# A change to a kernel

A Trainium2 kernel in raw Bass. Each change is traced through the code before it is run; then its result is given, and at the end why.

## The inputs

From the reference program:

~~~python
D_MODEL = 1024
BATCH = 1
SEQ = 2048
DEPTH = 1
ATTN_HEADS = 8
ATTN_KV_HEADS = 2
ATTN_HEAD_DIM = 64
ATTN_GROUP = ATTN_HEADS // ATTN_KV_HEADS
WINDOW = 128
ATTN_BLOCK = 128
ROT_DIM = ATTN_HEAD_DIM // 4
ROPE_THETA = 500000.0
ATTN_Q_WIDTH = ATTN_HEADS * ATTN_HEAD_DIM
ATTN_KV_WIDTH = ATTN_KV_HEADS * ATTN_HEAD_DIM
DN_HEADS = 4
DN_KEY_DIM = 128
DN_VAL_DIM = 128
DN_CONV = 4
DN_CHUNK = 64
DN_K_WIDTH = DN_HEADS * DN_KEY_DIM
DN_V_WIDTH = DN_HEADS * DN_VAL_DIM
DN_CONV_DIM = 2 * DN_K_WIDTH + DN_V_WIDTH
MIX_WIDTH = ATTN_Q_WIDTH + DN_V_WIDTH
FFN_HIDDEN = ((-(-8 * D_MODEL // 3) + 255) // 256) * 256
NORM_EPS = 1e-6
IN_SPLIT_SIZES = (ATTN_Q_WIDTH, ATTN_KV_WIDTH, ATTN_KV_WIDTH, DN_CONV_DIM,
                  DN_HEADS, DN_HEADS, DN_V_WIDTH, D_MODEL, D_MODEL)
IN_WIDTH = sum(IN_SPLIT_SIZES)
kernel_name = "hybrid_swa_sink_gdn_swiglu_adaln"
F32 = jnp.float32
_drawn_inputs = setup_inputs
def setup_inputs(seed: int = 0) -> dict:
    key = jax.random.key(seed)
    ks = jax.random.split(key, 24)
    D = D_MODEL
    def nrm(k, shape, fan_in):
        return jax.random.normal(k, shape, F32) * (fan_in ** -0.5)
    def gain(k, shape):
        return 1.0 + 0.02 * jax.random.normal(k, shape, F32)
    x = jax.random.normal(ks[0], (BATCH, SEQ, D), F32)
    c = jax.random.normal(ks[1], (BATCH, D), F32)
    offset = jax.random.randint(ks[2], (BATCH, 1), 0, 4096, dtype=jnp.int32)
    positions = offset + jnp.arange(SEQ, dtype=jnp.int32)[None, :]
    dt = jnp.exp(jax.random.uniform(ks[13], (DEPTH, DN_HEADS), F32,
                                    jnp.log(0.001), jnp.log(0.1)))
    return {
        "x": x,
        "c": c,
        "positions": positions,
        "ada_w": nrm(ks[3], (DEPTH, D, 6 * D), D),
        "ada_b": 0.01 * jax.random.normal(ks[4], (DEPTH, 6 * D), F32),
        "norm1_g": gain(ks[5], (DEPTH, D)),
        "w_in": nrm(ks[6], (DEPTH, D, IN_WIDTH), D),
        "conv_w": nrm(ks[7], (DEPTH, DN_CONV, 1, DN_CONV_DIM), DN_CONV),
        "q_norm_g": gain(ks[8], (DEPTH, ATTN_HEAD_DIM)),
        "k_norm_g": gain(ks[9], (DEPTH, ATTN_HEAD_DIM)),
        "sinks": 0.5 * jax.random.normal(ks[10], (DEPTH, ATTN_HEADS), F32),
        "a_log": jnp.log(jax.random.uniform(ks[11], (DEPTH, DN_HEADS), F32, 1.0, 16.0)),
        "dt_bias": dt + jnp.log(-jnp.expm1(-dt)),
        "dn_norm_g": gain(ks[12], (DEPTH, DN_VAL_DIM)),
        "w_branch": nrm(ks[14], (DEPTH, MIX_WIDTH, D), ATTN_Q_WIDTH),
        "w_out": nrm(ks[15], (DEPTH, D, D), D),
        "norm2_g": gain(ks[16], (DEPTH, D)),
        "w_gate_up": nrm(ks[17], (DEPTH, D, 2 * FFN_HIDDEN), D),
        "w_down": nrm(ks[18], (DEPTH, FFN_HIDDEN, D), FFN_HIDDEN),
    }
def setup_inputs(seed=0):
    import zlib
    import numpy as np
    out = dict(_drawn_inputs(seed))
    spreads = {}
    factors = {'ada_b': 3.852,
     'norm1_g': 6.297,
     'q_norm_g': 36.043,
     'k_norm_g': 33.046,
     'sinks': 200.0,
     'dn_norm_g': 22.564,
     'norm2_g': 15.323}
    for name, (base, spread) in spreads.items():
        noise = np.random.default_rng([zlib.crc32(name.encode()), seed]).standard_normal(out[name].shape)
        drawn = base * np.exp(spread * noise) if base else spread * noise
        out[name] = __import__('jax').numpy.asarray(drawn.astype(out[name].dtype))
    for name, factor in factors.items():
        out[name] = (out[name] * factor).astype(out[name].dtype)
    return out
~~~

## The kernel

This version passes the check below. Parts that the changes do not touch are left out, as marked.

~~~python
import concourse.bass as bass
from concourse import mybir
import numpy as np
P = 128
D = 1024
SEQ = 2048
HEADS, KV_HEADS, HEAD_DIM = 8, 2, 64
GROUP = HEADS // KV_HEADS
ROT = HEAD_DIM // 4
THETA = 500000.0
DN_HEADS, DN_DIM, TAPS = 4, 128, 4
FFN = 2816
EPS = 1e-6
KD = D // P
BLK = 512
NB = SEQ // BLK
NT = BLK // P
QKW = (HEADS + KV_HEADS) * HEAD_DIM
ATW = QKW + KV_HEADS * HEAD_DIM
DNT = 3 * DN_HEADS
NFT = FFN // P
FFN_GROUPS = ((0, 8), (8, 8), (16, 6))
HALO = TAPS - 1
PAIRS = tuple(i + GROUP * a for i in range(GROUP) for a in range(KV_HEADS))
# ... lines 25 to 30 stand in the diff
C_GA = C_Z + DN_HEADS * DN_DIM
C_GD = C_GA + D
U_BA = 0
U_DN = U_BA + 1
# ... lines 35 to 37 left out
U_BRANCH = U_GATE + 2 * KD
U_OUT = U_BRANCH + KD
U_FFN = U_OUT + 8
U_PER = U_FFN + 2 * NFT + 8 * len(FFN_GROUPS)
RING = 3
assert U_PER % RING == 0 and U_PER == 123
UW = 1024
J_BA = 0
J_DN = J_BA + 2
# ... lines 47 to 52 left out
J_PER = J_FFN + 2 * NFT + 8 * len(FFN_GROUPS)
# ... lines 54 to 60 left out
def u_ba(b):
    return U_BA + 2 if b else U_BA
def j_ba(b):
    return J_BA + 2 if b else J_BA
# ... lines 65 to 72 left out
    for first, count in FFN_GROUPS:
# ... lines 74 to 91 left out
        for _, count in FFN_GROUPS:
# ... lines 93 to 98 left out
def last_uses():
    found, j, halves = [], 0, 0
    for _, kind in UNITS:
# ... lines 102 to 104 left out
        else:
            j += 1 if kind == "bank" else 2
            found.append(("full", j))
# ... lines 108 to 117 stand in the diff
        self.sem, self.per, self.before = sem, per, before
# ... lines 119 to 125 stand in the diff
    size = {fp32: 4, fp32r: 4, i8: 1, i32: 4}
    top = [start]
    def at(name, shape, dt, offset):
        t = nc.alloc_sbuf_tensor_at(name, shape, dt, offset=offset)
        return t, offset + -(-int(np.prod(shape[1:])) * size[dt] // 32) * 32
    def sb(name, shape, dt=fp32):
        t, top[0] = at(name, shape, dt, top[0])
        return t
# ... lines 134 to 137 left out
    h_hi, o = at("h_hi", [P, KD, BLK], fp32r, zone1)
    h_lo, top[0] = at("h_lo", [P, KD, BLK], fp32r, o)
    zone2 = top[0]
    gates, top[0] = at("gates", [P, 2 * KD, BLK], fp32, zone2)
    h2_hi, o = at("h2_hi", [P, KD, BLK], fp32r, zone2)
    h2_lo, o = at("h2_lo", [P, KD, BLK], fp32r, o)
    ada_buf = [at(f"ada_buf{k}", [P, KD, 512], fp32, zone2 + k * KD * 512 * 4)[0] for k in range(2)]
# ... lines 145 to 149 left out
    hid_lo, top[0] = at("hid_lo", [P, 8, BLK], fp32r, o)
# ... lines 151 to 160 left out
    oA_lo, top[0] = at("oA_lo", [P, 4, BLK], fp32r, o)
    x1, o = at("x1", [P, KD, BLK], fp32, place_v)
    ada_buf += [at(f"ada_buf{2 + k}", [P, KD, 512], fp32, zone4 + k * KD * 512 * 4)[0] for k in range(2)]
    z_act = sb("z_act", [P, NT, DN_HEADS * DN_DIM])
# ... lines 165 to 170 stand in the diff
    place_d = zone5 + 18432
    place_s = zone5 + 22528
# ... lines 173 to 184 left out
    t_sq, _ = at("t_sq", [P, 2 * DN_HEADS, P], fp32, place_s)
# ... lines 186 to 193 left out
    t_o, mix_end = at("t_o", HW, fp32, place_o)
    nt_c, o = at("nt_c", [NBASE * NC, BASE, BASE], fp32, zone5 + 6144)
# ... lines 196 to 202 stand in the diff
    hs = []
    for k in range(2):
# ... lines 205 to 216 left out
    top[0] = max(mix_end, o)
    ident = sb("ident", [P, P])
    tri = sb("tri", [P, P])
# ... lines 220 to 225 stand in the diff
    cosb = sb("cosb", [P, SEQ // P, ROT // 2])
    sinb = sb("sinb", [P, SEQ // P, ROT // 2])
    taps = sb("taps", [P, DNT, TAPS])
    mod_a = sb("mod_a", [P, 2, KD])
    mod_b = sb("mod_b", [P, 2, KD])
    mod_g = sb("mod_g", [P, 2, KD])
    nrm_g = sb("nrm_g", [P, 2, KD])
# ... lines 233 to 238 left out
    neg_first = sb("neg_first", [P, 1])
# ... lines 240 to 245 stand in the diff
    al = sb("al", [P, DN_HEADS])
    snk = sb("snk", [P, HEADS])
    TH = [P, NT, DN_HEADS]
    g_e, g_b, g_nb, g_a, g_y, g_l, g_c, g_r, g_g, g_egc, g_dl, g_ed, g_ngc, g_negc, g_br, g_nbr, g_qe = [
# ... lines 250 to 262 left out
    turn, o = at("turn", [P, NPOS, ROT // 2], fp32, o)
# ... lines 264 to 267 left out
    gb = nc.alloc_psum_tensor("gb", [P, 4 * 512], fp32)
    mb = nc.alloc_psum_tensor("mb", [P, 4 * 512], fp32)
    def bank(j):
        return gb[:, (j % 4) * 512:(j % 4) * 512 + 512]
    def pair(j):
        return gb[:, (j % 4) * 512:(j % 4) * 512 + 1024].rearrange("p (t n) -> p t n", t=NT)
# ... lines 274 to 281 stand in the diff
        return mb[:, 0:1024].rearrange("p (b w n) -> p b w n", b=2, w=4)[:, :, 2 * old:2 * old + 2, :]
# ... lines 283 to 296 left out
    def sig(name, per, before=0):
        return Signal(nc.alloc_semaphore(name), per, before)
    w_loaded = [sig(f"w_loaded{s}", 16 * U_PER // RING) for s in range(RING)]
    w_high = sig("w_high", U_PER)
    w_ready = sig("w_ready", U_PER, RING)
    full = sig("full", J_PER, J_PER)
    half_done = sig("half_done", HALVES, HALVES)
    a_evac, v_evac = nc.alloc_semaphore("a_evac"), nc.alloc_semaphore("v_evac")
    conv_done = sig("conv_done", DNT)
    silu_done = sig("silu_done", DNT, 2)
    n_sq, n_scaled, n_high, n_ready = [sig(f"n_{s}", 2 * KD, KD) for s in ("sq", "scaled", "high", "ready")]
# ... lines 308 to 311 left out
    x1_out, x1_done = sig("x1_out", KD), sig("x1_done", KD)
    stored = sig("stored", 64, 64)
# ... lines 314 to 319 stand in the diff
    maxed, exped, probs_ready = [sig(s, 2 * NT) for s in ("maxed", "exped", "probs_ready")]
    probs_turned, probsT_ready = sig("probs_turned", 2 * NT), sig("probsT_ready", 2 * NT)
    attn_out, attn_saved = sig("attn_out", NT), sig("attn_saved", NT)
    tok_turned, d_sq, d_ssq, d_root, vr_ready, kd_ready, masked, gram, decays, f_ready, q_decayed = [
        sig(s, NT) for s in ("tok_turned", "d_sq", "d_ssq", "d_root", "vr_ready", "kd_ready", "masked", "gram", "decays",
                             "f_ready", "q_decayed")]
# ... lines 326 to 333 left out
        sig(s, NT) for s in ("x_prod", "x_ready", "y_prod", "t_merged", "ks_prod", "r_ready", "x2_prod", "x2_ready",
                             "up_prod", "u_merged")]
    z_prod, v_ready, kv_prod, s_ready = (sig("z_prod", NT), sig("v_ready", NT), sig("kv_prod", NT), sig("s_ready", NT, 1))
    o_sq, o_ssq, o_rstd, o_ready, o_turned, dn_saved = [
        sig(s, NT) for s in ("o_sq", "o_ssq", "o_rstd", "o_ready", "o_turned", "dn_saved")]
# ... lines 339 to 352 stand in the diff
    def wait_alone(eng, signal, value):
# ... lines 354 to 357 left out
    with nc.Block() as block:
        @block.sync
        def _(sp):
            for s in (w_ready, full, half_done, silu_done, stored, s_ready):
                sp.sem_inc(s.sem, s.before)
            sp.dma_start(cs[:], cond).then_inc(cond_in, 16)
            sp.dma_start(cbias[:], ada_bc).then_inc(cond_in, 16)
# ... lines 365 to 400 stand in the diff
                    sp.wait_ge(n_scaled.sem, n_scaled.at(0, KD))
                load_piece(turn)
            for dst, src in ((gains, qkg), (taps, conv_w), (dng, dn_g)):
                sp.dma_start(dst[:], src).then_inc(consts_in, 16)
            for dst, src in ((snk, sinks), (al, a_log), (dtb, dt_bias)):
                sp.dma_start(dst[:, :], src.to_broadcast([P, src.shape[1]])).then_inc(consts_in, 16)
            def clear_images():
                sp.wait_ge(pool_set, 1)
# ... lines 409 to 451 left out
            for b in range(NB):
                for u in range(U_PER):
# ... lines 454 to 484 left out
                    if b < LAST and u in (U_BRANCH + 3, U_BRANCH + 4):
                        if u == U_BRANCH + 3:
                            sp.wait_ge(kv_prod.sem, kv_prod.at(b, NT))
                        for k in (0, 2):
                            part = slice(4 * (u - U_BRANCH - 3) + k, 4 * (u - U_BRANCH - 3) + k + 2)
                            sp.dma_start(xs[:, part, :], x_t[b + 1, :, part, :]).then_inc(x_loaded.sem, 16)
# ... lines 491 to 496 left out
        def _(pool):
            pool.memset(tri[:, :], 1.0)
            pool.memset(gtm[:, :], 1.0)
            pool.memset(ones[:, :], 1.0)
            pool.memset(ident[:, :], 1.0)
# ... lines 502 to 507 stand in the diff
            pool.memset(state[:, :, :], 0.0)
# ... lines 509 to 518 left out
            pool.drain().then_inc(pool_set, 1)
# ... lines 520 to 552 left out
        def _(act):
# ... lines 554 to 561 left out
            def split(b, u):
                s = u % RING
                if b * U_PER + u >= NB * U_PER:
                    return
                act.wait_ge(w_loaded[s].sem, b * w_loaded[s].per + 16 * (u // RING + 1))
                unit_used(b, u - RING)
                act.activation(w_hi[s][:, :], w_raw[s][:, :], ACT.Copy).then_inc(w_high.sem, 1)
# ... lines 569 to 574 left out
            def norm_high(b, which, mod, k, hi):
                act.wait_ge(n_scaled.sem, n_scaled.at(b, KD * which + k + 1))
                act.activation(hi[:, k, :], nf[:, k % 2, :], ACT.Identity, bias=mod_b[:, mod, k:k + 1]
                               ).then_inc(n_high.sem, 1)
            def store_tiles(b, c):
                part = slice(2 * c, 2 * c + 2)
                act.wait_ge(x1_done.sem, x1_done.at(b, 2 * c + 2))
                act.dma_start(out_t[b, :, part, :], x1[:, part, :]).then_inc(stored.sem, 16)
# ... lines 583 to 598 stand in the diff
                act.activation(sinb[:, :, :], ang_r[:, :, :], ACT.Sin).then_inc(sin_done, 1)
                act.wait_ge(ang_done, 2)
                act.activation(cosb[:, :, :], ang[:, :, :], ACT.Sin).then_inc(sin_done, 1)
                act.wait_ge(consts_in, 16 * N_CONSTS)
                act.activation(nea[:, :], al[:, :], ACT.Exp).then_inc(nea_exp, 1)
            def channel_out(b, c):
                act.wait_ge(full.sem, full.at(b, j_dn(b, c) + 1))
                act.activation(qkv[:, c, HALO:], bank(j_dn(b, c)), ACT.Copy).then_inc(a_evac, 1)
            for b in range(NB):
# ... lines 608 to 614 stand in the diff
                    if c == 8:
# ... lines 616 to 624 left out
                    if c == 3:
# ... lines 626 to 629 left out
                        act.activation(g_c[:, :, :], g_l[:, :, :], ACT.Exp, scale=-1.0).then_inc(g_abs.sem, 1)
# ... lines 631 to 633 left out
                    if c == 9:
                        act.wait_ge(g_sums.sem, g_sums.at(b, 1))
                        act.activation(gcs[:, :, :, :], sums, ACT.Copy).then_inc(g_cp.sem, 1)
                        act.activation(g_egc[:, :, :], sums[:, 0], ACT.Exp)
                        act.activation(g_dl[:, :, :], sums[:, 1], ACT.Exp)
# ... lines 639 to 644 stand in the diff
                    act.activation(proj[:, :, c * 256:c * 256 + 256], pair(j), ACT.Copy).then_inc(a_evac, 2)
                def z_out(c):
                    j = J_Z + 2 * c
                    act.wait_ge(full.sem, full.at(b, j + 2))
                    act.activation(z_act[:, :, c * 256:c * 256 + 256], pair(j), ACT.Silu).then_inc(a_evac, 2)
# ... lines 650 to 817 left out
                for i in range(KD + 1):
# ... lines 819 to 822 left out
                    if i:
                        act.wait_ge(mg_full.sem, mg_full.at(b, i))
                        act.activation(mg_hi[:, i - 1, :], br_m[(i - 1) % 2][:, :], ACT.Copy).then_inc(mg_high.sem, 1)
                    if b < LAST:
                        for k in SQUARE_AT.get(i, ()):
                            if k == 0:
                                act.wait_ge(x_loaded.sem, x_loaded.at(b, 64))
                            norm_squares(b, NEXT, k, xs[:, k, :])
                split(b, U_OUT + 2)
# ... lines 832 to 837 stand in the diff
                        for k in SCALE_AT.get(i, ()):
                            norm_high(b, NEXT, 0, k, h_hi)
# ... lines 840 to 865 left out
        def _(dve):
# ... lines 867 to 872 left out
            def modulation(turn):
                v, half = divmod(ADA_PIECE[turn], 2)
# ... lines 875 to 896 stand in the diff
                        dve.drain()
                        last = dve.scalar_tensor_tensor(total, buf[:, k, :], cs[:, k:k + 1], total, ALU.mult, ALU.add)
                last.then_inc(ada_done, 1)
            def split(b, u):
                s = u % RING
                if b * U_PER + u >= NB * U_PER:
                    return
                dve.wait_ge(w_high.sem, b * U_PER + (u + 1))
                dve.tensor_tensor(w_lo[s][:, :], w_raw[s][:, :], w_hi[s][:, :].bitcast(fp32), ALU.subtract
                                  ).then_inc(w_ready.sem, 1)
            def norm_add(b, which, k):
                dve.wait_ge(n_sq.sem, n_sq.at(b, KD * which + k + 1))
                dve.drain()
                dve.tensor_tensor(n_acc[:, :], n_acc[:, :], n_sqb[:, k % 2, :], ALU.add).then_inc(n_added.sem, 1)
            def norm_mean(b, which):
                dve.wait_ge(n_stat.sem, n_stat.at(b, which + 1))
                dve.tensor_scalar(n_ss[:, :], mb[:, 0:NT], 1.0 / D, EPS, ALU.mult, ALU.add).then_inc(n_ms.sem, 1)
            def norm_scale(b, which, mod, k, x_tile):
                if k == 0:
                    dve.wait_ge(n_spread.sem, n_spread.at(b, which + 1))
                dve.drain()
                root = mb[:, 0:512] if mod else mb[:, 512:1024]
                dve.scalar_tensor_tensor(nf[:, k % 2, :], root, mod_a[:, mod, k:k + 1], x_tile,
                                         ALU.mult, ALU.mult).then_inc(n_scaled.sem, 1)
            def norm_low(b, which, mod, k, hi, lo):
# ... lines 922 to 948 stand in the diff
                dve.drain()
# ... lines 950 to 1009 left out
            for b in range(NB):
# ... lines 1011 to 1031 left out
                def gates_3():
                    dve.drain()
                    dve.wait_ge(g_ln.sem, g_ln.at(b, 1))
                    dve.tensor_tensor(g_c[:, :, :], g_c[:, :, :], g_l[:, :, :], ALU.add)
# ... lines 1036 to 1047 stand in the diff
                dve.tensor_copy(qkv[:, 0:8, 0:HALO], halo[:, 0:8, :])
                dve.drain()
                for c in range(DNT):
# ... lines 1051 to 1058 left out
                    dve.wait_ge(a_evac, emptied(b, j_dn(b, c) + 1, "A"))
# ... lines 1060 to 1093 left out
                def key_products(t):
# ... lines 1095 to 1098 left out
                        dve.scalar_tensor_tensor(st_nt[t % 2][:, h, :], m(0)[:, h, :], g_nbr[:, t, h:h + 1], t_dT[:, h, :],
                                                 ALU.mult, ALU.mult)
# ... lines 1101 to 1106 stand in the diff
                if b == 0:
                    ada_sums(4)
# ... lines 1109 to 1194 left out
                first = 0
# ... lines 1196 to 1300 left out
                for i in range(KD):
# ... lines 1302 to 1304 left out
                    if b < LAST and i < KD - 1:
                        while waiting:
                            norm_low(b, NEXT, 0, waiting.pop(0), h_hi, h_lo)
# ... lines 1308 to 1310 left out
                    if i > 1:
# ... lines 1312 to 1319 stand in the diff
                if b == 0:
# ... lines 1321 to 1357 left out
        def _(pe):
# ... lines 1359 to 1372 stand in the diff
                    last = pe.matmul(mb[:, t:t + 1], n_acc[:, t * P:t * P + P], ones[:, 0:1], start=True, stop=True)
                last.then_inc(n_stat.sem, 1)
            def norm_spread(b, which, k=1):
                pe.wait_ge(n_pow.sem, n_pow.at(b, which + 1))
# ... lines 1377 to 1394 stand in the diff
                    pe.wait_ge(a_evac if BANKS[g] == "A" else v_evac, emptied(0, g + 1, BANKS[g]))
            def by_feature(b, u, j, hi, lo, kk=range(KD), first=0, count=None):
                s, n = u % RING, 3 * len(kk)
                count = n if count is None else count
                if first == 0:
                    pe.wait_ge(w_ready.sem, w_ready.at(b, u + 1))
                    free_bank(b, j)
                for i in range(first, first + count):
                    k, part = kk[i // 3], i % 3
# ... lines 1404 to 1409 stand in the diff
                pe.wait_ge(w_ready.sem, w_ready.at(b, u + 1))
# ... lines 1411 to 1413 left out
                for t in range(NT):
                    for k in range(kn):
                        for part in range(3):
                            l = (lo if part == 1 else hi)[:, half * kn + k, t * P:t * P + P]
                            w = (w_lo if part == 2 else w_hi)[s][:, k * 256:k * 256 + 256]
                            first = half == 0 and k == 0 and part == 0 and t % 2 == 0
# ... lines 1420 to 1422 left out
            def turn_qk(b, t):
# ... lines 1424 to 1426 left out
                pe.transpose(m(1)[:, 0, :], qk[:, HEADS * HEAD_DIM:QKW], ident[:, :]).then_inc(qk_turned.sem, 1)
            for b in range(NB):
                def feature_pair(u, j, hi, lo, kk, ready, steps=1):
                    for k in kk:
                        ready(k)
                        for s in range(2):
                            last = by_feature(b, u + s, j + s * steps, hi, lo, kk, first=3 * k, count=3)
                            if k == kk[-1]:
                                last.then_inc(full.sem, 1 if s else steps)
# ... lines 1436 to 1457 stand in the diff
                        last.then_inc(full.sem, 2)
# ... lines 1459 to 1462 left out
                def turn_features(t):
# ... lines 1464 to 1476 stand in the diff
                        for h in range(4):
# ... lines 1478 to 1500 left out
                def fill(count):
                    count = min(count, 16 * 24 - left[0])
# ... lines 1503 to 1516 left out
                def score(t, g):
# ... lines 1518 to 1521 left out
                    for old, keys in enumerate((kT[t % 2], kT[(t + 1) % 2])):
                        for a in range(2):
                            for parity in range(2):
                                rows = slice(64 * parity, 64 * parity + 64)
# ... lines 1526 to 1699 left out
                for i in range(2, KD):
# ... lines 1701 to 1706 stand in the diff
                    u, j = u_dn(b + 1, 0), j_dn(b + 1, 0)
                    pe.wait_ge(n_ready.sem, n_ready.at(b, 4))
                    by_feature(b + 1, u, j, h_hi, h_lo, count=12)
                    norm_stat(b, out_norm(b))
                    pe.wait_ge(n_ready.sem, n_ready.at(b, KD))
                    by_feature(b + 1, u, j, h_hi, h_lo, first=12, count=12).then_inc(full.sem, 1)
                    norm_spread(b, out_norm(b), 0)
                    by_feature(b + 1, u + 1, j + 1, h_hi, h_lo).then_inc(full.sem, 1)
# ... lines 1715 to 1733 left out
def kernel(x, c, positions, ada_w, ada_b, norm1_g, w_in, conv_w, q_norm_g, k_norm_g, sinks, a_log, dt_bias,
# ... lines 1735 to 1739 left out
    w_in_, wb, wo, wgu, wd = f(w_in)[0], f(w_branch)[0], f(w_out)[0], f(w_gate_up)[0], f(w_down)[0]
    columns = np.concatenate([np.arange(h * HEAD_DIM, (h + 1) * HEAD_DIM) for h in PAIRS])
    w_in_ = np.concatenate([w_in_[:, columns], w_in_[:, HEADS * HEAD_DIM:]], axis=1)
# ... lines 1743 to 1747 left out
    def down(r0, kn, n0):
        part = wd[r0:r0 + kn * P, n0:n0 + P].reshape(kn, P, P).transpose(1, 0, 2).reshape(P, kn * P)
# ... lines 1750 to 1758 left out
    for first, count in FFN_GROUPS:
# ... lines 1760 to 1766 left out
    ins = {
# ... lines 1768 to 1776 left out
        "a_log": f(a_log),
# ... lines 1778 to 1783 stand in the diff
    arrays, args = {}, []
# ... lines 1785 to 1792 left out
~~~

## The check

Each version is built for the chip and then run in the instruction-level simulator with its race detector on. The run must end, and the outputs must be finite and agree with the reference within bounds. A version can fail by a data race, a semaphore race, a deadlock, NaN or inf, wrong values, a read of memory that it has not written, or a refusal by the build. The simulator fills memory that was never written with NaN and refuses most reads of bytes that still belong to an earlier tile. The race detector takes semaphore waits and drains, with what follows from them, as order. Queue order serves between TensorE's matmuls and transposes, except in the row-tile case below; on another engine it does not order a compute instruction's write after an earlier compute instruction's read, whatever the distance. It also counts as data races, when nothing orders them, two engines on one PSUM bank and 32-partition quadrant, reads included; two matmuls from different row tiles of one tiling mode into one bank and quadrant; and two Pool instructions in which different Q7 cores both read or both write the same 16 partitions, the cores being counted from each operand's start partition. A wait on an engine's compute instruction covers its earlier compute instructions. Most reads of SBUF or PSUM bytes last written under another tensor's name are refused, padding included.

## Change 1, to the kernel above

~~~diff
--- before.py
+++ after.py
@@ -25,6 +25,8 @@
 BASE = 32
 NBASE = P // BASE
 NC = NT * DN_HEADS
+GROUPS = P // 32
+GCK = 32 + NC
 C_DN = ATW
 C_BA = C_DN + DNT * P
 C_Z = C_BA + 2 * DN_HEADS
@@ -108,10 +110,12 @@
     return found, halves // NB
 LAST_USE, HALVES = last_uses()
 ADA_FIRST, ADA_TURNS = 4, 12
-ADA_PIECE = (2, 3, 0, 1) + tuple(range(4, 12))
+ADA_PIECE = (2, 0, 3, 1) + tuple(range(4, 12))
+ADA_ROWS = (0, 1, 2, 3, 8, 9)
+ADA_SUMS = (4, 5, 6, 7, 10, 11)
 ADA_BUFFER = (0, 1, 2, 3, 0, 1, 0, 1, 0, 1, 4, 4)
-ADA_LANDED = (16, 16, 16, 16, 32, 32, 48, 48, 64, 64, 16, 32)
-ADA_BANK = (4, 5, 6, 7, 2, 2, 2, 2, 2, 3, 2, 3)
+ADA_LANDED = (16, 16, 16, 16, 48, 48, 80, 80, 112, 112, 32, 64)
+ADA_BANK = (2, 3, 2, 3, 2, 2, 2, 2, 2, 3, 2, 3)
 ADA_ISSUE = {4: (4,), 7: (5,), 19: (6,), 21: (7,), U_OUT + 6: (8,), U_OUT + 8: (9,), U_FFN + 8: (10,), U_FFN + 16: (11,)}
 class Signal:
     def __init__(self, sem, per, before=0):
@@ -119,7 +123,7 @@
     def at(self, b, n):
         return b * self.per + (self.before + n)
 def layer_program(nc, x, cond, pos, ada_w, ada_bc, g1, g2, qkg, sinks, a_log, dt_bias, conv_w,
-                  dn_g, wstream, out):
+                  dn_g, w_ba_cols, wstream, out):
     fp32, fp32r, i8, i32 = mybir.dt.float32, mybir.dt.float32r, mybir.dt.int8, mybir.dt.int32
     ALU, ACT, AX = mybir.AluOpType, mybir.ActivationFunctionType, mybir.AxisListType
     start = -(-nc.sbuf_base // 64) * 64 if not callable(nc.sbuf_base) else -(-nc.sbuf_base() // 64) * 64
@@ -165,6 +169,8 @@
     ada_late, o = at("ada_late", [P, 2, 512], fp32, top[0] - 8192)
     n_sqb = sb("n_sqb", [P, 2, BLK])
     n_acc = sb("n_acc", [P, BLK])
+    gc_full, o = at("gc_full", [GCK, DN_HEADS, P], fp32, top[0] - 6144)
+    gc_diag, _ = at("gc_diag", [GCK, DN_HEADS, P], fp32r, o)
     zone5 = top[0]
     HW = [P, DN_HEADS, P]
     place_t = zone5 + 20480
@@ -196,7 +202,7 @@
     tmp_c, _ = at("tmp_c", [NBASE * NC, BASE * BASE // 4], fp32, o)
     inv_c, _ = at("inv_c", [NBASE * NC, BASE, BASE], fp32, zone5 + 18432)
     acc = [at(f"conv_acc{k}", [P, BLK], fp32, place_t + 2048 * k)[0] for k in range(2)]
-    ba_sb, _ = at("ba_sb", [2 * DN_HEADS, BLK], fp32, place_d)
+    ba_sb, _ = at("ba_sb", [P, BLK], fp32, place_d)
     xs, o = at("xs", [P, KD, BLK], fp32, zone5)
     ada_buf += [at("ada_buf4", [P, KD, 512], fp32, zone5)[0]]
     nf, o = at("nf", [P, 2, BLK], fp32, o)
@@ -220,6 +226,12 @@
     gtm = sb("gtm", [P, P])
     ones = sb("ones", [P, P])
     ident_r = sb("ident_r", [P, P], fp32r)
+    w_ba = sb("w_ba", [P, KD, 32])
+    gather8 = sb("gather8", [P, 2 * DN_HEADS])
+    of_head = sb("of_head", [P, DN_HEADS])
+    of_tile = sb("of_tile", [P, 2, NT])
+    rows_of = sb("rows_of", [GCK, NT, P], fp32r)
+    g_wide = sb("g_wide", [P, GCK])
     above = sb("above", [P, P], fp32r)
     m_prev = sb("m_prev", [P, P], i8)
     gains = sb("gains", [P, 2, HEAD_DIM])
@@ -240,6 +252,7 @@
     minus_half = sb("minus_half", [P, 16])
     plus_half = sb("plus_half", [P, DN_HEADS])
     minus_one = sb("minus_one", [P, DN_HEADS])
+    of_32 = sb("of_32", [P, 1])
     cs = sb("cs", [P, KD])
     dtb = sb("dtb", [P, DN_HEADS])
     nea = sb("nea", [P, DN_HEADS])
@@ -274,8 +287,7 @@
     def m(i, heads=4):
         return mb[:, i * 512:i * 512 + heads * P].rearrange("p (h n) -> p h n", h=heads)
     def ada_bank(turn):
-        k = ADA_BANK[turn]
-        return (mb if k < 4 else gb)[:, k % 4 * 512:k % 4 * 512 + 512]
+        return mb[:, ADA_BANK[turn] * 512:ADA_BANK[turn] * 512 + 512]
     def ada_total(turn):
         return ada_sum[:, turn % 3, :] if turn < 8 else ada_late[:, turn % 2, :]
     def halves(old):
@@ -314,6 +326,7 @@
     ba_evac, ba_turned = sig("ba_evac", 1), sig("ba_turned", 1)
     g_exp, g_add, g_abs, g_y1, g_ln, g_ready, g_sums, g_cp, g_diff, g_all = [
         sig(f"s_g_{s}", 1) for s in ("exp", "add", "abs", "y1", "ln", "ready", "sums", "cp", "diff", "all")]
+    gc_rows, gc_spread, gc_high, gc_ready = [sig(s, 1) for s in ("gc_rows", "gc_spread", "gc_high", "gc_ready")]
     at_squared, at_ssq, at_rstd, qk_ready, qk_turned, qT_ready = [
         sig(s, NT) for s in ("at_squared", "at_ssq", "at_rstd", "qk_ready", "qk_turned", "qT_ready")]
     scores, own_copied = [sig(s, 2 * NT) for s in ("scores", "own_copied")]
@@ -339,14 +352,14 @@
     oT_high, oT_ready = sig("oT_high", 2), sig("oT_ready", 2)
     gate_open, mg_full, mg_high, mg_ready = [sig(s, KD) for s in ("gate_open", "mg_full", "mg_high", "mg_ready")]
     hid_high, hid_ready = sig("hid_high", NFT), sig("hid_ready", NFT)
-    consts_in, cond_in, pool_set, pos_in = [
-        nc.alloc_semaphore(s) for s in ("consts_in", "cond_in", "pool_set", "pos_in")]
+    consts_in, cond_in, pool_set, pos_in, picks_set, picks_summed, w_ba_in = [
+        nc.alloc_semaphore(s) for s in ("consts_in", "cond_in", "pool_set", "pos_in", "picks_set", "picks_summed", "w_ba_in")]
     ada_in = [nc.alloc_semaphore(f"ada_in{k}") for k in range(5)]
-    c_silu, ada_done, ada_prod, ada_read, ang_done, sin_done, nea_exp = [
-        nc.alloc_semaphore(s) for s in ("c_silu", "ada_done", "ada_prod", "ada_read", "ang_done", "sin_done",
-                                        "nea_exp")]
+    c_silu, ada_rows, ada_kept, ada_done, ada_prod, ada_read, ang_done, sin_done, nea_exp = [
+        nc.alloc_semaphore(s) for s in ("c_silu", "ada_rows", "ada_kept", "ada_done", "ada_prod", "ada_read", "ang_done",
+                                        "sin_done", "nea_exp")]
     zeroed = nc.alloc_semaphore("zeroed")
-    ada_half = [nc.alloc_semaphore(f"ada_half{k}") for k in range(1, 4)]
+    ada_half = [nc.alloc_semaphore(f"ada_half{k}") for k in range(4)]
     x_half = nc.alloc_semaphore("x_half")
     alone = nc.alloc_semaphore("alone")
     N_CONSTS, N_COND = 6, 4
@@ -365,36 +378,32 @@
             sp.dma_start(nrm_g[:, 0, :], g1).then_inc(cond_in, 16)
             sp.dma_start(nrm_g[:, 1, :], g2).then_inc(cond_in, 16)
             first_half, last_half = slice(0, 4), slice(4, 8)
-            def load_piece(turn, some=slice(0, KD)):
+            def load_piece(turn):
                 k = ADA_BUFFER[turn]
-                sp.dma_start(ada_buf[k][:, some, :], ada_w[ADA_PIECE[turn]][:, some, :]).then_inc(ada_in[k], 16)
-            def load_half(turn):
-                sp.dma_start(ada_buf[turn][:, first_half, :], ada_w[ADA_PIECE[turn]][:, first_half, :]
-                             ).then_inc(ada_half[turn - 1], 16)
+                sp.dma_start(ada_buf[k][:, first_half, :], ada_w[ADA_PIECE[turn]][:, first_half, :]
+                             ).then_inc(ada_half[turn] if turn < ADA_FIRST else ada_in[k], 16)
+                sp.dma_start(ada_buf[k][:, last_half, :], ada_w[ADA_PIECE[turn]][:, last_half, :]).then_inc(ada_in[k], 16)
             def load_unit_at_once(u):
                 sp.dma_start(w_raw[u][:, :], wstream[u]).then_inc(w_loaded[u].sem, 16)
             load_piece(0)
-            load_half(1)
-            load_piece(1, last_half)
             sp.dma_start(xs[:, first_half, :], x_t[0, :, first_half, :]).then_inc(x_half, 16)
             sp.dma_start(xs[:, last_half, :], x_t[0, :, last_half, :]).then_inc(x_loaded.sem, 16)
-            load_half(2)
-            load_piece(2, last_half)
-            load_unit_at_once(0)
-            load_unit_at_once(1)
-            load_half(3)
-            load_piece(3, last_half)
-            load_unit_at_once(2)
+            load_piece(1)
+            for u in range(RING):
+                load_unit_at_once(u)
+            sp.dma_start(w_ba[:, :, :], w_ba_cols).then_inc(w_ba_in, 16)
+            load_piece(2)
+            load_piece(3)
             sp.dma_start(pos_i[:, :], pos).then_inc(pos_in, 16)
             def load_unit(b, u):
                 sp.wait_ge(w_ready.sem, b * U_PER + (u + 1))
                 sp.dma_start(w_raw[u % RING][:, :], wstream[UNITS[b * U_PER + u][0]]).then_inc(w_loaded[u % RING].sem, 16)
             def load_later(turn):
                 former = [t for t in range(turn) if ADA_BUFFER[t] == ADA_BUFFER[turn]]
-                if former and former[-1]:
-                    sp.wait_ge(ada_done, former[-1])
+                if former and former[-1] in ADA_ROWS:
+                    sp.wait_ge(ada_rows, ADA_ROWS.index(former[-1]) + 1)
                 elif former:
-                    sp.wait_ge(ada_prod, 1)
+                    sp.wait_ge(ada_done, ADA_SUMS.index(former[-1]) + 1)
                 if turn == 8:
                     sp.wait_ge(v_evac, emptied(0, J_OUT, "V"))
                 if turn == 10:
@@ -502,6 +511,7 @@
             pool.memset(minus_half[:, :], -0.5)
             pool.memset(plus_half[:, :], 0.5)
             pool.memset(minus_one[:, :], -1.0)
+            pool.memset(of_32[:, :], 1.0 / 32)
             pool.memset(neg_first[:, :], -1e30)
             pool.memset(m_prev[:, :], 1)
             pool.memset(halo[:, :, :], 0.0)
@@ -583,16 +593,30 @@
             act.wait_ge(pool_set, 1)
             act.activation(ident_r[:, :], ident[:, :], ACT.Copy)
             act.activation(above[:, :], gtm[:, :], ACT.Copy, scale=-1e30)
+            act.wait_ge(picks_summed, 1)
+            act.activation(rows_of[:, :, :], of_tile[0:GCK, 0, :].unsqueeze(2).to_broadcast([GCK, NT, P]), ACT.Copy
+                           ).then_inc(picks_set, 1)
+            def keep_rows(turn):
+                act.wait_ge(ada_rows, ADA_ROWS.index(turn) + 1)
+                if turn == 3:
+                    act.wait_ge(ada_prod, 1)
+                act.activation(ada_total(turn), ada_bank(turn), ACT.Copy).then_inc(ada_kept, 1)
+            keep_rows(0)
             act.wait_ge(x_half, 16)
             for k in range(KD):
                 if k == 4:
                     act.wait_ge(x_loaded.sem, 16)
                 norm_squares(0, -1, k, xs[:, k, :])
-            split(0, 0)
-            split(0, 1)
-            split(0, 2)
-            act.wait_ge(ada_read, ADA_FIRST)
-            for k in range(KD):
+            keep_rows(1)
+            for u in range(RING):
+                split(0, u)
+            act.wait_ge(ada_read, 2)
+            for k in range(4):
+                norm_high(0, -1, 0, k, h_hi)
+            keep_rows(2)
+            keep_rows(3)
+            act.wait_ge(ada_read, 4)
+            for k in range(4, KD):
                 norm_high(0, -1, 0, k, h_hi)
             def constants():
                 act.wait_ge(ang_done, 1)
@@ -608,7 +632,7 @@
                 if b:
                     split(b, u_ba(b) + 2)
                 act.wait_ge(full.sem, full.at(b, j_ba(b) + 2))
-                act.activation(ba_sb[:, :], bank(j_ba(b))[0:2 * DN_HEADS, :], ACT.Copy).then_inc(a_evac, 2)
+                act.activation(ba_sb[:, :], bank(j_ba(b)), ACT.Copy).then_inc(a_evac, 2)
                 ba = mb[:, 0:NT * 8].rearrange("p (t n) -> p t n", t=NT)
                 sums = mb[:, 512:512 + 32].rearrange("p (a t h) -> p a t h", a=2, t=NT)
                 for c in range(DNT + 1):
@@ -639,6 +663,8 @@
                     if c == 11:
                         act.wait_ge(g_diff.sem, g_diff.at(b, 1))
                         act.activation(g_ed[:, :, :], g_r[:, :, :], ACT.Exp).then_inc(g_all.sem, 1)
+                        act.wait_ge(gc_spread.sem, gc_spread.at(b, 1))
+                        act.activation(gc_diag[:, :, :], gc_full[:, :, :], ACT.Copy).then_inc(gc_high.sem, 1)
                 def token_out(c):
                     j = J_AT + 2 * c
                     act.wait_ge(full.sem, full.at(b, j + 2))
@@ -832,6 +858,8 @@
                 for i in range(8):
                     act.wait_ge(x1_out.sem, x1_out.at(b, i + 1))
                     norm_squares(b, out_norm(b), i, x1[:, i, :])
+                    if b == 0 and i in (4, 7):
+                        keep_rows(8 + i // 7)
                     if i < 7 or b < LAST:
                         split(b, U_OUT + i + 3)
                     if b < LAST:
@@ -875,22 +903,17 @@
                 dve.wait_ge(ada_prod, turn + 1)
                 dst = (mod_b, mod_a, mod_g)[v % 3][:, v // 3, half * 4:half * 4 + 4]
                 dve.tensor_tensor(dst, ada_bank(turn)[:, 0:4], cbias[:, v, half * 4:half * 4 + 4], ALU.add).then_inc(ada_read, 1)
-                if turn in (1, 9):
-                    dve.drain()
-                    dve.tensor_scalar(mod_a[:, v // 3, :], mod_a[:, v // 3, :], 1.0, None, ALU.add)
-                    dve.drain()
-                    dve.tensor_tensor(mod_a[:, v // 3, :], mod_a[:, v // 3, :], nrm_g[:, v // 3, :], ALU.mult)
+                if v % 3 == 1:
+                    dve.drain()
+                    dve.tensor_scalar(dst, dst, 1.0, None, ALU.add)
+                    dve.drain()
+                    dve.tensor_tensor(dst, dst, nrm_g[:, v // 3, half * 4:half * 4 + 4], ALU.mult)
                     dve.drain()
             def ada_sums(turn):
                 buf, total = ada_buf[ADA_BUFFER[turn]], ada_total(turn)
-                if turn < ADA_FIRST:
-                    dve.wait_ge(ada_half[turn - 1], 16)
-                else:
-                    dve.wait_ge(ada_in[ADA_BUFFER[turn]], ADA_LANDED[turn])
-                    dve.wait_ge(ada_prod, turn - 1)
+                dve.wait_ge(ada_in[ADA_BUFFER[turn]], ADA_LANDED[turn])
+                dve.wait_ge(ada_prod, turn)
                 for k in range(KD):
-                    if turn < ADA_FIRST and k == 4:
-                        dve.wait_ge(ada_in[turn], 16)
                     if k == 0:
                         last = dve.tensor_scalar(total, buf[:, k, :], cs[:, 0:1], None, ALU.mult)
                     else:
@@ -922,27 +945,45 @@
                 dve.wait_ge(n_high.sem, n_high.at(b, KD * which + k + 1))
                 dve.scalar_tensor_tensor(lo[:, k, :], nf[:, k % 2, :], mod_b[:, mod, k:k + 1],
                                          hi[:, k, :].bitcast(fp32), ALU.add, ALU.subtract).then_inc(n_ready.sem, 1)
+            dve.wait_ge(pool_set, 1)
+            dve.memset(g_wide[:, :], 0.0)
+            dve.tensor_reduce(gather8[:, :], ident[:, :].rearrange("p (q c) -> p c q", c=32)[:, 0:2 * DN_HEADS, :], AX.X, ALU.add)
+            dve.tensor_reduce(of_head[:, :], ident[:, :].rearrange("p (q h) -> p h q", h=DN_HEADS), AX.X, ALU.add)
+            dve.tensor_reduce(of_tile[:, :, :], ident[:, 0:64].rearrange("p (a t h) -> p a t h", a=2, t=8)[:, :, 0:NT, :],
+                              AX.X, ALU.add)
+            dve.drain()
+            dve.tensor_tensor(of_tile[:, 0, :], of_tile[:, 0, :], of_tile[:, 1, :], ALU.add).then_inc(picks_summed, 1)
             dve.wait_ge(cond_in, 16 * N_COND)
             dve.wait_ge(c_silu, 1)
-            ada_sums(1)
             for k in range(1, KD):
                 norm_add(0, -1, k)
-            ada_sums(2)
             norm_mean(0, -1)
             modulation(0)
+            split(0, 0)
             modulation(1)
-            ada_sums(3)
-            norm_scale(0, -1, 0, 0, xs[:, 0, :])
+            def first_scale(k):
+                norm_scale(0, -1, 0, k, xs[:, k, :])
+            def first_low(k):
+                norm_low(0, -1, 0, k, h_hi, h_lo)
+            first_scale(0)
+            split(0, 1)
+            first_low(0)
+            first_scale(1)
+            split(0, 2)
+            first_low(1)
+            for k in (2, 3):
+                first_scale(k)
+                first_low(k)
             modulation(2)
-            split(0, 0)
+            first_scale(4)
+            first_scale(5)
             modulation(3)
-            split(0, 1)
-            for k in range(1, KD + 1):
-                if k < KD:
-                    norm_scale(0, -1, 0, k, xs[:, k, :])
-                norm_low(0, -1, 0, k - 1, h_hi, h_lo)
-                if k == 4:
-                    split(0, 2)
+            first_low(4)
+            first_scale(6)
+            first_low(5)
+            first_scale(7)
+            first_low(6)
+            first_low(7)
             def angles():
                 dve.wait_ge(pos_in, 16)
                 dve.tensor_copy(pos_f[:, :], pos_i[:, :])
@@ -1036,12 +1077,19 @@
                     dve.drain()
                     dve.tensor_tensor(g_c[:, :, :], g_c[:, :, :], g_a[:, :, :], ALU.add)
                     dve.drain()
-                    dve.tensor_tensor(g_g[:, :, :], g_c[:, :, :], nea[:, :].unsqueeze(1).to_broadcast(TH), ALU.mult
-                                      ).then_inc(g_ready.sem, 1)
+                    dve.tensor_tensor(g_g[:, :, :], g_c[:, :, :], nea[:, :].unsqueeze(1).to_broadcast(TH), ALU.mult)
+                    for c in (0, 32):
+                        last = dve.tensor_tensor(g_wide[:, c:c + NC].rearrange("p (t h) -> p t h", t=NT), g_c[:, :, :],
+                                                 nea[:, :].unsqueeze(1).to_broadcast(TH), ALU.mult)
+                    last.then_inc(g_ready.sem, 1)
                 def gates_4():
                     dve.wait_ge(g_cp.sem, g_cp.at(b, 1))
                     dve.tensor_scalar(g_ngc[:, :, :], gcs[:, 0], -1.0, None, ALU.mult)
                     dve.tensor_tensor(g_r[:, :, :], gcs[:, 1], gcs[:, 0], ALU.subtract).then_inc(g_diff.sem, 1)
+                    dve.wait_ge(gc_rows.sem, gc_rows.at(b, 1))
+                    dve.tensor_tensor(gc_full[:, :, :], m(2)[0:GCK, 0:1, :].to_broadcast([GCK, DN_HEADS, P]),
+                                      of_head[0:GCK, :].unsqueeze(2).to_broadcast([GCK, DN_HEADS, P]), ALU.mult
+                                      ).then_inc(gc_spread.sem, 1)
                 ba = mb[:, 0:NT * 8].rearrange("p (t n) -> p t n", t=NT)
                 if b:
                     split(b, u_ba(b) + 2)
@@ -1101,6 +1149,9 @@
                     dve.tensor_tensor(st_at[t % 2][:, :, :], m(1), t_dT[:, :, :], ALU.mult).then_inc(f_ready.sem, 1)
                     q_cols = qkv[:, 0:4, HALO + t * P:HALO + t * P + P]
                     dve.tensor_tensor(q_cols, q_cols, t_E[:, :, :], ALU.mult).then_inc(q_decayed.sem, 1)
+                dve.wait_ge(gc_high.sem, gc_high.at(b, 1))
+                dve.tensor_tensor(gc_diag[32:GCK, :, :], gc_full[32:GCK, :, :], gc_diag[32:GCK, :, :].bitcast(fp32), ALU.subtract
+                                  ).then_inc(gc_ready.sem, 1)
                 split(b, U_AT + 2)
                 dve.wait_ge(g_all.sem, g_all.at(b, 1))
                 dve.tensor_scalar(g_negc[:, :, :], g_egc[:, :, :], -1.0, None, ALU.mult)
@@ -1312,8 +1363,6 @@
                         norm_add(b, out_norm(b), i - 1)
                     if i < KD - 1:
                         split(b, U_OUT + i + 3)
-                    if b == 0 and i in (3, 5):
-                        ada_sums(8 + i // 5)
                 norm_add(b, out_norm(b), KD - 1)
                 while waiting:
                     norm_low(b, NEXT, 0, waiting.pop(0), h_hi, h_lo)
@@ -1359,14 +1408,30 @@
             pe.wait_ge(pool_set, 1)
             pe.wait_ge(c_silu, 1)
             def ada_product(turn):
-                pe.wait_ge(ada_done, turn)
-                if turn >= ADA_FIRST + 2:
+                if turn in ADA_ROWS:
+                    pe.wait_ge(ada_kept, ADA_ROWS.index(turn) + 1)
+                    one = of_32
+                else:
+                    pe.wait_ge(ada_done, ADA_SUMS.index(turn) + 1)
                     pe.wait_ge(ada_read, turn - 1)
+                    one = ones
                 total = ada_total(turn)
                 for k in range(4):
-                    last = pe.matmul(ada_bank(turn)[:, k:k + 1], total[:, k * P:k * P + P], ones[:, 0:1],
+                    last = pe.matmul(ada_bank(turn)[:, k:k + 1], total[:, k * P:k * P + P], one[:, 0:1],
                                      start=True, stop=True)
                 last.then_inc(ada_prod, 1)
+            def ada_row_sums(turn):
+                if turn >= 2:
+                    pe.wait_ge(ada_read, turn - 1)
+                if turn >= ADA_FIRST:
+                    pe.wait_ge(ada_in[ADA_BUFFER[turn]], ADA_LANDED[turn])
+                for k in range(KD):
+                    if turn < ADA_FIRST and k % 4 == 0:
+                        pe.wait_ge(ada_in[turn] if k else ada_half[turn], 16)
+                    rows = slice(32 * (k % GROUPS), 32 * (k % GROUPS) + 32)
+                    last = pe.matmul(ada_bank(turn)[rows, :], cs[:, k:k + 1].to_broadcast([P, 32]),
+                                     ada_buf[ADA_BUFFER[turn]][:, k, :], start=(k < GROUPS), stop=(k >= GROUPS))
+                last.then_inc(ada_rows, 1)
             def norm_stat(b, which):
                 pe.wait_ge(n_added.sem, n_added.at(b, (KD - 1) * (which + 1)))
                 for t in range(NT):
@@ -1377,18 +1442,12 @@
                 for t in range(NT):
                     last = pe.matmul(m(k)[:, t, :], n_rs[:, t:t + 1].to_broadcast([P, P]), ident[:, :], start=True, stop=True)
                 last.then_inc(n_spread.sem, 1)
-            pe.wait_ge(ada_in[0], 16)
-            for k in range(KD):
-                for i in range(4):
-                    last = pe.matmul(ada_bank(0)[:, i:i + 1], ada_buf[0][:, k, i * P:i * P + P], cs[:, k:k + 1],
-                                     start=(k == 0 and i == 0), stop=(k == KD - 1), skip_group_check=True)
-            last.then_inc(ada_prod, 1)
+            ada_row_sums(0)
+            ada_product(0)
+            ada_row_sums(1)
+            norm_stat(0, -1)
             ada_product(1)
-            norm_stat(0, -1)
-            ada_product(2)
             norm_spread(0, -1)
-            ada_product(3)
-            pe.wait_ge(ada_read, ADA_FIRST)
             def free_bank(b, j):
                 g = b * J_PER + j - 4
                 if g >= 0:
@@ -1404,6 +1463,16 @@
                     w = (w_lo if part == 2 else w_hi)[s][:, k * P:k * P + P]
                     r = (lo if part == 1 else hi)[:, k, :]
                     last = pe.matmul(bank(j), w, r, start=(i == 0), stop=(i == n - 1))
+                return last
+            def by_group(b, u, j, hi, lo):
+                pe.wait_ge(w_ready.sem, w_ready.at(b, u + 1))
+                pe.wait_ge(w_ba_in, 16)
+                free_bank(b, j)
+                for part in (hi, lo):
+                    for k in range(KD):
+                        rows = slice(32 * (k % GROUPS), 32 * (k % GROUPS) + 32)
+                        last = pe.matmul(bank(j)[rows, :], w_ba[:, k, :], part[:, k, :].bitcast(fp32),
+                                         start=(part is hi and k < GROUPS), stop=(part is lo and k >= GROUPS))
                 return last
             def by_token(b, u, j, half, hi, lo, kn=4):
                 s = u % RING
@@ -1436,22 +1505,36 @@
                 def feature_unit(u, j, hi, lo, steps=1):
                     by_feature(b, u, j, hi, lo).then_inc(full.sem, steps)
                 if b == 0:
-                    feature_pair(U_BA, J_BA, h_hi, h_lo, range(KD), lambda k: pe.wait_ge(n_ready.sem, k + 1), 2)
+                    for k in range(KD):
+                        if k == 3:
+                            ada_row_sums(2)
+                        if k == 4:
+                            ada_product(2)
+                            ada_row_sums(3)
+                            ada_product(3)
+                        pe.wait_ge(n_ready.sem, k + 1)
+                        for c in range(2):
+                            last = by_feature(b, U_DN + c, J_DN + c, h_hi, h_lo, first=3 * k, count=3)
+                            if k == KD - 1 and c == 0:
+                                by_group(b, U_BA, J_BA, h_hi, h_lo).then_inc(full.sem, 2)
+                            if k == KD - 1:
+                                last.then_inc(full.sem, 1)
                 else:
-                    feature_unit(u_ba(b), j_ba(b), h_hi, h_lo, steps=2)
-                for c in range(2 if b else 1, DNT):
+                    by_group(b, u_ba(b), j_ba(b), h_hi, h_lo).then_inc(full.sem, 2)
+                for c in range(2, DNT):
                     feature_unit(u_dn(b, c), j_dn(b, c), h_hi, h_lo)
                     if c == 2:
                         pe.wait_ge(a_evac, emptied(b, j_ba(b) + 2, "A"))
                         pe.sem_inc(alone, 1)
                         for t in range(NT):
-                            last = pe.transpose(mb[:, t * 8:t * 8 + 8], ba_sb[:, t * P:t * P + P], ident[0:8, 0:8])
+                            last = pe.matmul(mb[:, t * 8:t * 8 + 8], ba_sb[:, t * P:t * P + P], gather8[:, :], start=True, stop=True)
                         last.then_inc(ba_turned.sem, 1)
                     if c == 8:
                         pe.wait_ge(g_ready.sem, g_ready.at(b, 1))
                         g2d = g_g[:, :, :].rearrange("p t h -> p (t h)")
                         pe.matmul(mb[:, 512:528], tri[:, :], g2d, start=True, stop=True)
                         pe.matmul(mb[:, 528:544], ones[:, :], g2d, start=True, stop=True).then_inc(g_sums.sem, 1)
+                        pe.matmul(m(2)[0:GCK, 0, :], g_wide[:, :], tri[:, :], start=True, stop=True).then_inc(gc_rows.sem, 1)
                 def token_half(u, j, half):
                     last = by_token(b, u + half, j, half, h_hi, h_lo)
                     if half:
@@ -1464,13 +1547,13 @@
                     if t == 0:
                         pe.wait_ge(silu_done.sem, silu_done.at(b, 8))
                         pe.wait_ge(g_all.sem, g_all.at(b, 1))
+                        pe.wait_ge(picks_set, 1)
+                        pe.wait_ge(gc_ready.sem, gc_ready.at(b, 1))
                     else:
                         pe.wait_ge(f_ready.sem, f_ready.at(b, t))
                         if b == 0:
                             pe.wait_ge(ada_read, 4 + t)
-                    for h in range(4):
-                        pe.matmul(m(3)[:, h, :], g_g[:, t, h:h + 1].to_broadcast([P, P]), tri[:, :],
-                                  start=(h == 0), stop=True, skip_group_check=True)
+                    pe.matmul(m(3), rows_of[:, t, :], gc_diag[:, :, :], start=True, stop=True, skip_group_check=True)
                     for i in range(3):
                         if t == 0 and i == 2:
                             pe.wait_ge(silu_done.sem, silu_done.at(b, DNT))
@@ -1701,6 +1784,8 @@
                     if i == 3 and b < LAST:
                         norm_spread(b, NEXT)
                     feature_unit(U_OUT + i, J_OUT + i, mg_hi, mg_lo)
+                    if b == 0 and i in (3, 6):
+                        ada_row_sums(8 + i // 6)
                     if b == 0 and i in (5, 7):
                         ada_product(8 + i // 7)
                 if b < LAST:
@@ -1778,6 +1863,7 @@
         "dt_bias": f(dt_bias),
         "conv_w": f(conv_w)[0].reshape(TAPS, DNT, P).transpose(2, 1, 0),
         "dn_g": f(dn_norm_g).reshape(P, 1),
+        "w_ba": w_in_[:, C_BA:C_BA + 32].reshape(KD, P, 32).transpose(1, 0, 2),
         "wstream": np.stack(units),
     }
     nc = _bacc.Bacc("TRN2", target_bir_lowering=False, num_devices=1, dynamic_dma_scratch_size=1024)
~~~

### Trace

1. The hunks, in order.
   - Constants: GROUPS=4, GCK=48, ADA_PIECE, ADA_ROWS/ADA_SUMS, ADA_LANDED, ADA_BANK.
   - SBUF: `gc_full`/`gc_diag` over `n_sqb`; `ba_sb` widened to 128 partitions; new `w_ba`, `gather8`, `of_head`, `of_tile`, `rows_of`, `g_wide`, `of_32`.
   - `ada_bank` now lies only in `mb`. New semaphores gc_*, `picks_*`, `w_ba_in`, `ada_rows`, `ada_kept`, and a fourth `ada_half`.
   - SP: each piece loads in two halves; `load_later` waits change.
   - ACT: `rows_of`, `keep_rows`, reordered start, full `ba_sb` copy, `gc_diag`.
   - DVE: half-wise `modulation`, shorter `ada_sums`, selector reduces, new start order, `g_wide`, `gc_full`, the low part of `gc_diag`.
   - PE: `ada_row_sums`, `by_group`, interleaved DN units 0 and 1 in block 0, gather matmul, one decay matmul, row sums 8 and 9 in U_OUT.
   - Host: `w_ba`.

2. Are the ada buffers reloaded safely? Buffer 0 serves turns 0, 4, 6, 8. Turn 4 waits `ada_rows`>=1, turn 6 `ada_done`>=1, turn 8 `ada_done`>=3. Buffer 1 gives `ada_rows`>=2, then `ada_done`>=2 and 4. Turn 11 waits 5. Turn 0 adds 16 to `ada_in[0]`, since its first half goes to `ada_half[0]`; later turns add 32, giving 48, 80, 112. Buffer 4 gives 32, 64. These equal ADA_LANDED, and every wait takes the full sum, so partial DMA increments cannot satisfy it.

3. Row-sum arithmetic: each k writes 32 identical rows in quadrant k%4; `start` for k<4 clears only that bank and quadrant, as the Trainium skill's PSUM page gives the zero region. k=4..7 accumulates. Product with `of_32`=1/32 sums 4×32 rows to the full dot product. Correct.

4. PSUM banks 2 and 3 at start. PE writes bank 2 (turn 0), ACT `keep_rows(0)` waits `ada_rows`>=1, product 0 waits `ada_kept`>=1, DVE reads after `ada_prod`>=1. Row sums 2 wait `ada_read`>=1, and row sums 3 (bank 3) wait >=2. Meanwhile `norm_stat` is in bank 0 and the root in bank 1. `keep_rows(3)` rewrites `ada_sum[0]` and waits `ada_prod`>=1. No bank meets two engines here.

5. Does the start deadlock? DVE needs `pool_set` only before `picks_summed`; ACT then builds `rows_of`, keeps turn 0, squares, keeps turn 1, splits. PE: row sums 0, product 0, row sums 1, stat, product 1, spread. DVE reaches `modulation(0)`, `split(0, 0)`, `modulation(1)`. PE's k=0..2 need `n_ready` 1..3; k=3 issues row sums 2 before waiting for `n_ready` 4. ACT does highs 0..3, then `keep_rows(2)`; PE k=4 issues product 2, row sums 3, product 3. DVE after low 3 waits `ada_prod`>=3, scales 4 and 5, waits >=4. Every wait has an earlier supplier.

6. Are the halves of mod_a and mod_b ready? Pieces 2, 0, 3, 1 give mod_a first half, mod_b first half, mod_a second, mod_b second. `first_scale(4)` follows turn 2's closing drain. `first_low(4)` follows `modulation(3)` with no drain between: is its `mod_b` read stale? Its wait `n_high` 5 depends on ACT's high 4, which waited `ada_read`>=4, incremented by that very write. Ordered. `nf[1]` at k=5 is rewritten after low 3, with `norm_scale`'s drain.

7. The `full` count in block 0. At k=7 the DN-0 `last` carries +1 and sits before `by_group`, whose end carries +2; DN-1 carries +1. Values run 1, 3, 4. The BA wait is 2, DN-0's is 3, both met only at 3; DN-1's is 4. The TensorE page says MATMULs complete in program order, so no early pass and no race. Banks are 0, 2, 3 of `gb`.

8. `by_group` uses `w_ba` [128,32] fp32 with `h_hi`/`h_lo` bitcast to fp32; quadrant k%4, start on the first four, lo accumulated. `w_ba_in` is waited. `gather8[p,c]`=1 where p%32==c, so the matmul sums four quadrants into tokens × 8. PE's view of `gather8` is ordered through ACT's earlier `picks_summed` wait and then `a_evac`. For b>0, h is ready because the previous block's tail waited `n_ready` KD.

9. `ba_sb` covers zone5+18432..20480, which is `nf[1]` on all partitions. ACT's write follows `full` from matmuls that waited all eight `n_ready`, so DVE's and its own `nf` reads are over. `conv_acc` starts at 20480, hence no overlap.

10. Gate path: `g_wide` columns 0..15 and 32..47 are written each block, 16..31 zeroed once. `g_ready` rides on the last write and covers `g_g`. PE writes m(2)[0:48]; older bank 2 readers on DVE precede `g_ready`. `gc_full` takes one PSUM input and `of_head` (p%4==h). ACT copies to fp32r; DVE replaces rows 32..47 by full minus rounded, both inputs starting in quadrant 1. `rows_of[r,t,:]` is 1 for r in 4t..4t+3 and 32+4t..32+4t+3, so K=48 gives high plus low: the former cumulative sum. PE waits `gc_ready` and `picks_set`.

11. Aliasing: `gc_full` is n_sqb[0] (2048 bytes), `gc_diag` n_sqb[1]; `n_acc` is untouched. DVE consumed `n_sqb` in `norm_add` before `gc_spread`. Next squares come after PE and DVE results downstream of the decays, and write `n_sqb` before it is read.

12. U_OUT, block 0. Row sums 8 run after unit 3; the load issued at U_OUT+6 needs unit U_OUT+2 split, which precedes it. ACT keeps at i=4, needing only unit 4; PE's product 8 is after unit 5. Row sums 9 after unit 6, kept at i=7, product after unit 7. No cycle. Row sums 8 wait `ada_read`>=7, while turn 7 also used bank 2: is its read done? The placement of `modulation(7)` is in left-out lines; the printed `pe.wait_ge(ada_read, 4 + t)` puts turns 4 to 7 in the token phase, ahead of the merges PE waits for. `ada_late` over `z_act` is written after `x1_out`. h2's writes into buffers 0 and 1 follow ACT's `ada_rows` waits.

13. Space grows by about 3.4 KB per partition; the total cannot be formed. Host order `dn_g`, `w_ba`, `wstream` matches the parameters.

14. No printed line gives a failure. The riskiest new access is row sums 8 on bank 2 against turn 7's read, closed by DVE's later signals that PE waits for before U_OUT; next is the `mod_b` read, closed by `n_high` 5. The forecast is a pass.

Verdict before the run: it passes the check (chance of passing: 77 in 100).

### Result

The version passed the check. It also gave the right result on a Trainium2 chip.

## Why change 1 passed

A near version failed with a data race:

~~~text
RaceCondition: Single-core race (core 0)
READ(ada_buf0_63) without proper synchronization with prior op WRITE(ada_buf0_63) that updates ada_in0 to 96, but this READ only waited on ada_in0 >= 80. The prior op is SDMA packets on HWDGE queue of SP (qSPDynamicHW) engines 0,1,2,3,4,5,6,7,8,9,10,11,12,13,14,15 (#156 on engine 0).
Prior Instruction I-453 :  SP DMACopy wait:S[v_evac]>=16 out=[dt.float32@ada_buf0_63_set:[[4096, 128], [1, 2048]]] in=[dt.float32@in_ada_w_set+4194304:[[4096, 128], [1, 2048]]] queue=qSPDynamicHW mode=Copy oob_is_err=True cce_op=AluOpType.bypass single_packet=False ant_dge_precooked=True  update:S[ada_in0]+=16
[cut]
~~~

From that version to this one:

~~~diff
--- before.py
+++ after.py
@@ -115,5 +115,5 @@
 ADA_SUMS = (4, 5, 6, 7, 10, 11)
 ADA_BUFFER = (0, 1, 2, 3, 0, 1, 0, 1, 0, 1, 4, 4)
-ADA_LANDED = (32, 32, 32, 32, 48, 48, 64, 64, 80, 80, 16, 32)
+ADA_LANDED = (16, 16, 16, 16, 48, 48, 80, 80, 112, 112, 32, 64)
 ADA_BANK = (2, 3, 2, 3, 2, 2, 2, 2, 2, 3, 2, 3)
 ADA_ISSUE = {4: (4,), 7: (5,), 19: (6,), 21: (7,), U_OUT + 6: (8,), U_OUT + 8: (9,), U_FFN + 8: (10,), U_FFN + 16: (11,)}
~~~

The easiest break is the landing count. `load_piece` now issues two DMAs, each with a 16 increment. For turns below `ADA_FIRST` the first half goes to `ada_half`; later both halves go to `ada_in[k]`. Buffer 0 serves turns 0, 4, 6 and 8, so `ada_in[0]` reaches 16, 48, 80 and 112. Buffer 1 does the same for turns 1, 5, 7 and 9, and buffer 4 reaches 32 and 64. The kept line is `ADA_LANDED = (16, 16, 16, 16, 48, 48, 80, 80, 112, 112, 32, 64)`, which `ada_sums` and, for turns 8 and 9, `ada_row_sums` wait for; for turns 0 to 3 `ada_row_sums` waits for a literal 16.

The near version differs only there and has 80 for turn 8, the total after turn 6. Its message names I-453 writing `ada_buf0`, bringing `ada_in0` to 96 = 80 + 16, against a read that waited for 80. The source offset 4194304 is 8 × 524288 elements, piece 8; 2048 elements per partition is its first half. The reader is likely the matmul of `ada_row_sums(8)`; the message does not print its instruction. Turns 6, 7, 9, 10 and 11 were also short by count there; no printed message names them.

The rule is in the message, and the Trainium skill's DMA page agrees: only the full count means that all data landed.

The trace in hindsight. Step 2 decided it: it recounted 16, 48, 80, 112 and 32, 64 and matched them to `ADA_LANDED`.

Step 12 is false in "puts turns 4 to 7 in the token phase". The printed `pe.wait_ge(ada_read, 4 + t)` runs for t = 1 to 3, so it waits for at most 7 reads, which covers turns 4 to 6. Turn 7's read would be the eighth.

Step 14's "closed by DVE's later signals" for that read on bank 2 therefore rested on left-out lines; so did step 10's claim about older bank 2 readers. The pass shows that the detector found no race on either in the run. The other recounted numbers hold, about 3.4 KB of growth (3392 bytes) among them.

To carry over. When a load is split into several DMAs on one semaphore, recompute the cumulative landing count of every later turn of that buffer, counting any half that goes to another semaphore separately.
